# A change to a kernel

A Trainium2 kernel in Tile. Each change is traced through the code before it is run; then its result is given, and at the end why.

## The inputs

From the reference program:

~~~python
D_MODEL = 1024
BATCH = 1
SEQ = 1024
DEPTH = 1
CTX_LEN = 256
GRID_W = 64
HEAD_DIM = 128
N_HEADS_GDN = 4
N_HEADS_RET = 4
W_GDN = N_HEADS_GDN * HEAD_DIM
W_RET = N_HEADS_RET * HEAD_DIM
MIX_WIDTH = W_GDN + W_RET
IN_COLS = 4 * W_GDN + 4 * N_HEADS_GDN + 4 * W_RET
CONV_K = 5
CHUNK = 64
D_FF = ((8 * D_MODEL + 3 * 256 - 1) // (3 * 256)) * 256
ROPE_THETA = 10000.0
ROPE_SEQ_PAIRS = 16
ROPE_ROW_PAIRS = 24
ROPE_COL_PAIRS = 24
HALF = HEAD_DIM // 2
NORM_EPS = 1e-6
kernel_name = "hybrid_gdn_retention_dit_block"
_drawn_inputs = setup_inputs
def setup_inputs(seed: int = 0) -> dict:
    key = jax.random.key(seed)
    ks = jax.random.split(key, 19)
    f32 = jnp.float32
    def nrm(k, shape, scale):
        return scale * jax.random.normal(k, shape, f32)
    x = nrm(ks[0], (BATCH, SEQ, D_MODEL), 1.0)
    c = nrm(ks[1], (BATCH, D_MODEL), 1.0)
    ctx = nrm(ks[2], (BATCH, CTX_LEN, D_MODEL), 1.0)
    c_ctx = nrm(ks[3], (D_MODEL,), 1.0)
    ada_w = nrm(ks[4], (DEPTH, D_MODEL, 6 * D_MODEL), D_MODEL ** -0.5)
    ada_b = nrm(ks[5], (DEPTH, 6 * D_MODEL), 0.02)
    norm_mix_g = 1.0 + nrm(ks[6], (DEPTH, D_MODEL), 0.05)
    norm_ffn_g = 1.0 + nrm(ks[7], (DEPTH, D_MODEL), 0.05)
    w_in = nrm(ks[8], (DEPTH, D_MODEL, IN_COLS), D_MODEL ** -0.5)
    conv_w = nrm(ks[9], (DEPTH, CONV_K, 3 * W_GDN), CONV_K ** -0.5)
    gdn_a_log = jnp.log(jax.random.uniform(ks[10], (DEPTH, 2, N_HEADS_GDN), f32, 1.0, 16.0))
    dt = jnp.exp(jax.random.uniform(ks[11], (DEPTH, 2, N_HEADS_GDN), f32, math.log(1e-3), math.log(1e-1)))
    gdn_dt_bias = dt + jnp.log(-jnp.expm1(-dt))
    gdn_norm_g = 1.0 + nrm(ks[12], (DEPTH, HEAD_DIM), 0.05)
    heads = jnp.arange(N_HEADS_RET, dtype=f32)
    ret_decay_logit = jnp.log(2.0 ** (5.0 + heads) - 1.0) + nrm(ks[13], (DEPTH, 2, N_HEADS_RET), 0.01)
    ret_norm_g = 1.0 + nrm(ks[14], (DEPTH, HEAD_DIM), 0.05)
    w_out = nrm(ks[15], (DEPTH, MIX_WIDTH, D_MODEL), MIX_WIDTH ** -0.5)
    w_ffn_in = nrm(ks[16], (DEPTH, D_MODEL, 2 * D_FF), D_MODEL ** -0.5)
    w_ffn_out = nrm(ks[17], (DEPTH, D_FF, D_MODEL), D_FF ** -0.5)
    final_g = 1.0 + nrm(ks[18], (D_MODEL,), 0.05)
    return {"x": x, "c": c, "ctx": ctx, "c_ctx": c_ctx, "ada_w": ada_w, "ada_b": ada_b,
            "norm_mix_g": norm_mix_g, "norm_ffn_g": norm_ffn_g, "w_in": w_in, "conv_w": conv_w,
            "gdn_a_log": gdn_a_log, "gdn_dt_bias": gdn_dt_bias, "gdn_norm_g": gdn_norm_g,
            "ret_decay_logit": ret_decay_logit, "ret_norm_g": ret_norm_g, "w_out": w_out,
            "w_ffn_in": w_ffn_in, "w_ffn_out": w_ffn_out, "final_g": final_g}
def setup_inputs(seed=0):
    import zlib
    import numpy as np
    out = dict(_drawn_inputs(seed))
    spreads = {}
    factors = {'gdn_norm_g': 3.69, 'ret_norm_g': 3.294}
    for name, (base, spread) in spreads.items():
        noise = np.random.default_rng([zlib.crc32(name.encode()), seed]).standard_normal(out[name].shape)
        drawn = base * np.exp(spread * noise) if base else spread * noise
        out[name] = jnp.asarray(drawn.astype(out[name].dtype))
    for name, factor in factors.items():
        out[name] = (out[name] * factor).astype(out[name].dtype)
    return out
~~~

## The kernel

This version passes the check below. Parts that the changes do not touch are left out, as marked.

~~~python
from contextlib import ExitStack, nullcontext
from itertools import zip_longest
import numpy as np
import concourse.bass as bass
import concourse.tile as tile
from concourse import mybir
F32 = mybir.dt.float32
F32R = mybir.dt.float32r
I32 = mybir.dt.int32
AF = mybir.ActivationFunctionType
ALU = mybir.AluOpType
AX = mybir.AxisListType
PSUM = bass.MemoryType.PSUM
DRAM = bass.MemoryType.DRAM
P = 128
D = 1024
KT = D // P
NCTX = 256
NLAT = 1024
NTOK = NCTX + NLAT
TT = NTOK // P
LT = NLAT // P
H = 4
DFF = 2816
FT = DFF // P
EPS = 1e-6
NEG = -200.0
GROUPS = ["rv", "rk", "rq", "rg", "z"]
class Stop(Exception):
    pass
def build(nc, tc, ap, dbg=None, stop=None, marks=None):
    root = ExitStack()
    V, S, G, T, SY = nc.vector, nc.scalar, nc.gpsimd, nc.tensor, nc.sync
    def pool(name, bufs=1, side=None, space=None):
# ... lines 35 to 42 left out
        p = es.enter_context(tc.tile_pool(name=name, bufs=bufs, **kw))
# ... lines 44 to 47 left out
    def close(p):
        p_close.pop(id(p)).close()
    def dump(name, t):
        if dbg is not None and name in dbg:
            SY.dma_start(ap["dbg_" + name], t)
    def checkpoint(name):
        if dbg is not None:
            marks.append((name, int(nc.cur_bb.bb.instructions[-1].name.split("-")[-1])))
        if stop == name:
            raise Stop()
    def bc(a, shape, axis):
        return a.unsqueeze(axis).to_broadcast(shape)
    C = pool("consts")
    dr = pool("scratch", space=DRAM)
    PS = {}
    def banks(**tags):
        if PS:
            close(PS["pool"])
        PS.update(pool=pool("psum", space=PSUM), tags=tags)
    def bank(tag, name):
        return PS["pool"].tile([P, 512], F32, tag=tag, name=name, bufs=PS["tags"][tag])
    def bank_a(name):
        return bank("pa", name)
    def bank_b(name):
        return bank("pb", name)
    def bank_c(name):
        return bank("pc", name)
    EIGHT = ["pa", "pa", "pb", "pb", "pa", "pb", "pc", "pc"]
    def const(name, shape):
        t = C.tile(shape, F32, tag=name, name=name)
        S.dma_start(t, ap[name])
        return t
    def rsqrt(pl, x, n, tag):
        y = pl.tile([P, n], F32, tag=tag + "y", name=tag + "y")
        t = pl.tile([P, n], I32, tag=tag + "t", name=tag + "t")
        u = pl.tile([P, n], F32, tag=tag + "u", name=tag + "u")
        V.tensor_scalar(t, x.bitcast(I32), 1, None, ALU.logical_shift_right)
        V.tensor_scalar(y.bitcast(I32), t, -1, 0x5F3759DF, ALU.mult, ALU.add)
        for _ in range(3):
            V.tensor_tensor(u, y, y, ALU.mult)
            V.scalar_tensor_tensor(u, u, -0.5, x, ALU.mult, ALU.mult)
            V.scalar_tensor_tensor(y, u, 1.5, y, ALU.add, ALU.mult)
        return y
    def rsqrt_mean(pl, q, n, tag, num, x=None):
        s = pl.tile([P, n], F32, tag=tag + "s", name=tag + "s")
        y = pl.tile([P, n], F32, tag=tag + "y", name=tag + "y")
        u = pl.tile([P, n], F32, tag=tag + "u", name=tag + "u")
        if x is None:
            S.activation(s, q, AF.Sqrt, bias=epsb, scale=1.0 / num)
            x = pl.tile([P, n], F32, tag=tag + "x", name=tag + "x")
            V.tensor_scalar(x, q, -0.5 / num, -0.5 * EPS, ALU.mult, ALU.add)
# ... lines 99 to 110 left out
    def softplus(pl, x, n, tag):
        a = pl.tile([P, n], F32, tag=tag + "a", name=tag + "a")
        s = pl.tile([P, n], F32, tag=tag + "s", name=tag + "s")
        q = pl.tile([P, n], F32, tag=tag + "q", name=tag + "q")
        V.scalar_tensor_tensor(a, x, -1.0, x, ALU.mult, ALU.max)
        S.activation(a, a, AF.Exp, scale=-1.0)
# ... lines 117 to 128 left out
    try:
        cc = const("cc", [P, KT, 2])
        ident = const("ident", [P, P])
        ones = const("ones", [P, P])
# ... lines 133 to 135 left out
        epsb = C.tile([P, 1], F32, tag="epsb", name="epsb")
        V.memset(epsb, EPS)
        LH = pool("lh")
        hhi = LH.tile([P, KT, NTOK], F32R, tag="hhi", name="hhi")
        hlo = LH.tile([P, KT, NTOK], F32R, tag="hlo", name="hlo")
        W = pool("w", bufs=2)
        R1 = pool("r1", bufs=2)
        P0 = pool("p0", side="right")
        csl = C.tile([P, KT, 2], F32, tag="csl", name="csl")
# ... lines 145 to 147 left out
        def load_x(t, q=S):
            xx = P0.tile([P, D], F32, tag="xt", name="xt", bufs=6)
            q.dma_start(xx, ap["ctx"][t * P:(t + 1) * P, :] if t < 2 else ap["x"][(t - 2) * P:(t - 1) * P, :])
            xts[t] = xx
        XGROUPS = [[2,3],[4,5],[6,7,8,9],[0,1]]
        cs2 = C.tile([P, KT, 2, 2], F32R, tag="cs2", name="cs2")
        S.activation(cs2[:, :, 0, :], csl, AF.Copy)
        V.tensor_tensor(cs2[:, :, 1, :], csl, cs2[:, :, 0, :].bitcast(F32), ALU.subtract)
        for k in range(KT):
            for i in range(2):
                w = P0.tile([P, 1024], F32, tag="adaw", name="adaw", bufs=5)
                last_ada = SY.dma_start(w, ap["ada_w"][k * P:(k + 1) * P, i * 1024:(i + 1) * 1024]).ins
                whi = P0.tile([P, 1024], F32R, tag="adahi", name="adahi", bufs=3)
                wlo = P0.tile([P, 1024], F32R, tag="adalo", name="adalo", bufs=3)
# ... lines 162 to 174 left out
        for i in range(2):
            rows = P0.tile([4, 1024], F32, tag="adaw", name="rows", bufs=5)
# ... lines 177 to 181 left out
        ada = C.tile([P, 16, 2], F32, tag="adaT", name="adaT")
# ... lines 183 to 185 left out
        amix = C.tile([P, 2, KT], F32, tag="amix", name="amix")
        bmix = C.tile([P, 2, KT], F32, tag="bmix", name="bmix")
# ... lines 188 to 190 left out
        def modulate(src, k, j, sl):
            n = sl.stop - sl.start
            a, b = amix[:, j, k:k + 1], bmix[:, j, k:k + 1]
            S.activation(hhi[:, k, sl], src, AF.Identity, bias=b, scale=a)
            hf = P0.tile([P, 512], F32, tag="hf", name="hf", bufs=2)
            V.tensor_scalar(hf[:, :n], src, a, b, ALU.mult, ALU.add)
            (V if k%2 else G).tensor_tensor(hlo[:, k, sl], hf[:, :n], hhi[:, k, sl].bitcast(F32), ALU.subtract)
        for gi, grp in enumerate(XGROUPS):
# ... lines 199 to 203 left out
            ms = P0.tile([P, n], F32, tag="ms%d" % gi, name="ms")
            for i, t in enumerate(grp):
                junk = P0.tile([P, D], F32, tag="junk", name="junk", bufs=1)
# ... lines 207 to 212 left out
            if gi < 2:
                xnT = P0.tile([P, KT, 256], F32, tag="xnT%d" % gi, name="xnT%d" % gi)
# ... lines 215 to 229 left out
        R2 = pool("r2", bufs=2)
        W2 = pool("w2", bufs=2)
        RD = {"rk": 0, "rv": 1, "rq": 2, "rg": 3}
        rd = dr.tile([TT, P, 4, 512], F32, tag="rd", name="rd")
        zd = dr.tile([LT, P, 512], F32, tag="zd", name="zd")
        def split(raw, hi, lo, e):
            S.activation(hi, raw, AF.Copy)
            e.tensor_tensor(lo, raw, hi.bitcast(F32), ALU.subtract)
        ada2 = C.tile([P, 2, KT], F32, tag="ada2", name="ada2")
        grow = [dr.tile([1, D], F32, tag="grow%d" % i, name="grow%d" % i) for i in range(2)]
        def ada_rest(c, half):
            c0 = c * D + half * 512
            acc = R2.tile([P, 512], F32, tag="acc", name="acc", bufs=1)
            for k in range(KT):
                if k % 2 == 0:
                    w = R2.tile([P, 2, 512], F32, tag="adaw2", name="adaw2", bufs=2)
                    SY.dma_start(w, ap["ada_w"][k * P:(k + 2) * P, c0:c0 + 512].rearrange("(a p) n -> p a n", p=P))
                if k == 0:
                    V.tensor_scalar(acc, w[:, 0], csl[:, k, 0:1], None, ALU.mult)
                else:
                    V.scalar_tensor_tensor(acc, w[:, k % 2], csl[:, k, 0:1], acc, ALU.mult, ALU.add)
            ps = bank_b("gr")
            if c in (2, 5):
                row = R2.tile([1, 512], F32, tag="row", name="row", bufs=1)
                SY.dma_start(row, ap["adarow"][c0:c0 + 512].unsqueeze(0))
                T.matmul(ps[:1, :], ones[:, 0:1], acc, start=True, stop=True)
                V.tensor_tensor(row, row, ps[:1, :], ALU.add)
                SY.dma_start(grow[0 if c == 2 else 1][:, half * 512:(half + 1) * 512], row)
            else:
                for k in range(4):
                    T.matmul(ps[:, 2 * k:2 * k + 2], acc[:, k * P:(k + 1) * P], ones[:, 0:2], start=True, stop=True)
                ks = slice(half * 4, half * 4 + 4)
                o = ada2[:, c - 3, ks]
                V.tensor_tensor(o, ps[:, 0:8].rearrange("p (k t) -> p k t", t=2)[:, :, 0],
                                adab[:, 8 * c + 4 * half:8 * c + 4 * half + 4], ALU.add)
                if c == 4:
                    V.scalar_tensor_tensor(o, o, 1.0, gffn[:, ks], ALU.add, ALU.mult)
        def weights(src, shape, e, pl, q=S, after=None):
            raw = pl.tile([P] + shape, F32, tag="wraw", name="wraw")
            if after is None:
                q.dma_start(raw, src)
            else:
                with tc.issue_after(after):
                    q.dma_start(raw, src)
            hi = pl.tile([P] + shape, F32R, tag="whi", name="whi")
            lo = pl.tile([P] + shape, F32R, tag="wlo", name="wlo")
            split(raw, hi, lo, e)
            return hi, lo
        def token_major(g, tiles, finish, store, pl, q=S, after=None):
            w = [weights(ap["wt"][g, :, 4 * kh:4 * kh + 4, :], [4, 256], V, pl, q, after) for kh in range(2)]
            c0 = (g % 2) * 256
            for t in tiles:
# ... lines 282 to 288 left out
                res = R1.tile([P, 256], F32, tag="res", name="res")
# ... lines 290 to 293 left out
        def fin_rope(t, o, res):
            cos, sin = rope[:, t, 0:64], rope[:, t, 64:128]
            ra = R1.tile([P, 2, 2, 64], F32, tag="ra", name="ra")
            o4 = o.rearrange("p (h a d) -> p h a d", a=2, d=64)
            r4 = res.rearrange("p (h a d) -> p h a d", a=2, d=64)
            V.tensor_tensor(ra.rearrange("p h a d -> p (h a) d"), o.rearrange("p (g d) -> p g d", d=64),
                            bc(cos, [P, 4, 64], 1), ALU.mult)
            for a in range(2):
                V.tensor_tensor(r4[:, :, a, :], o4[:, :, 1 - a, :], bc(sin, [P, 2, 64], 1), ALU.mult)
            for a, op in ((0, ALU.subtract), (1, ALU.add)):
                G.tensor_tensor(r4[:, :, a, :], ra[:, :, a, :], r4[:, :, a, :], op)
        def fin_copy(t, o, res):
            S.activation(res, o, AF.Copy)
        def fin_gate(t, o, res):
            S.activation(res, o, AF.Silu)
        LAT, ALL = list(range(2, TT)), list(range(2, TT)) + [0, 1]
# ... lines 310 to 313 left out
        GS = pool("gs", side="right")
        sm = {n: GS.tile([P, TT * 8], F32, tag=n, name=n)
              for n in ("g", "G", "nG", "Gt", "neG", "gl", "beta", "ab", "kds")}
        nk = GS.tile([P, TT, H], F32, tag="nk", name="nk")
        nq = GS.tile([P, LT, H], F32, tag="nq", name="nq")
        cw = GS.tile([P, 12, 5], F32, tag="cw", name="cw")
        SY.dma_start(cw, ap["cw"])
        grow_d = dr.tile([TT * 8, P], F32, tag="grow_d", name="grow_d")
        sd = dr.tile([TT, P, 10, 512], F32, tag="sd", name="sd")
        kd = sd[:, :, 4, :].rearrange("t p (h j) -> t p h j", j=P)
        vd = sd[:, :, 5, :].rearrange("t p (h j) -> t p h j", j=P)
        qd = dr.tile([LT, P, H, P], F32, tag="qd", name="qd")
        def c8(t, d):
            return slice(t * 8 + d * 4, t * 8 + d * 4 + 4)
        AB = pool("ab", side="right")
        small = {}
        for n in ("alog", "dtb"):
            small[n] = AB.tile([P, 8], F32, tag=n, name=n)
            SY.dma_start(small[n], ap[n].partition_broadcast(P))
        tri = AB.tile([P, 2, P], F32, tag="tri", name="tri")
        SY.dma_start(tri, ap["tri"])
        CHUNKS = [(0, 256), (256, 512), (768, 512)]
        wabr = AB.tile([P, KT, 16], F32, tag="wabr", name="wabr")
        SY.dma_start(wabr, ap["wab"])
        wab = AB.tile([P, KT, 32], F32R, tag="wab", name="wab")
        split(wabr, wab[:, :, 0:16], wab[:, :, 16:32], V)
        abc = AB.tile([32, NTOK], F32, tag="abc", name="abc")
# ... lines 341 to 346 left out
        ps = bank_b("abT")
        for t in range(TT):
            T.transpose(ps[:, t * 32:(t + 1) * 32], abc[:, t * P:(t + 1) * P], ident[:32, :32])
        abT = AB.tile([P, TT, 32], F32, tag="abT", name="abT")
        V.tensor_copy(abT.rearrange("p t c -> p (t c)"), ps[:, :TT * 32])
        xa = AB.tile([P, TT, 16], F32, tag="xa", name="xa")
        V.tensor_tensor(xa, abT[:, :, 0:16], abT[:, :, 16:32], ALU.add)
        av = AB.tile([P, TT * 8], F32, tag="av", name="av")
        V.tensor_tensor(av.rearrange("p (t c) -> p t c", c=8), xa[:, :, 0:8],
                        bc(small["dtb"], [P, TT, 8], 1), ALU.add)
        nA = AB.tile([P, 8], F32, tag="nA", name="nA")
        S.activation(nA, small["alog"], AF.Exp)
        V.tensor_scalar(nA, nA, -1.0, None, ALU.mult)
        sp = softplus(AB, av, TT * 8, "sp")
# ... lines 361 to 366 left out
        ps = bank_b("G")
# ... lines 368 to 372 left out
            V.tensor_copy(sm["G"].rearrange("p (t d h) -> p t d h", d=2, h=4)[:, :, d, :],
                          ps[:, d * 40:(d + 1) * 40].rearrange("p (t h) -> p t h", h=4))
        V.tensor_copy(sm["Gt"], ps[:, 80:160])
        V.tensor_scalar(sm["nG"], sm["G"], -1.0, None, ALU.mult)
# ... lines 377 to 381 left out
        ps = bank_b("GT")
        T.transpose(ps[:80, :P], sm["G"], ident)
        gT = AB.tile([80, P], F32, tag="gT", name="gT")
# ... lines 385 to 387 left out
        CV = pool("cv", side="right")
        def conv_block(b, y, lat):
            whi, wlo = weights(ap["wg"][b], [KT, P], G if b % 2 else V, W)
            u = CV.tile([P, NTOK], F32, tag="u", name="u", bufs=2)
            for c0, n in (CHUNKS[1:] if lat else CHUNKS):
                ps = bank_c("b2")
                o = ps[:, :n]
                for k in range(KT):
                    hh, hl = hhi[:, k, c0:c0 + n], hlo[:, k, c0:c0 + n]
                    T.matmul(o, whi[:, k, :], hh, start=(k == 0), stop=False)
                    T.matmul(o, whi[:, k, :], hl, start=False, stop=False)
                    T.matmul(o, wlo[:, k, :], hh, start=False, stop=(k == KT - 1))
                S.activation(u[:, c0:c0 + n], o, AF.Copy)
                S.activation(y[:, c0:c0 + n], o, AF.Copy, scale=cw[:, b, 2:3])
            segs = [(NCTX, NLAT)] if lat else [(0, NCTX), (NCTX, NLAT)]
            for i, e in ((0, V), (1, V), (3, V), (4, V)):
                for s0, n in segs:
                    sh = i - 2
                    lo, hi = s0 + max(0, -sh), s0 + n - max(0, sh)
                    e.scalar_tensor_tensor(y[:, lo:hi], u[:, lo + sh:hi + sh], cw[:, b, i:i + 1], y[:, lo:hi],
                                           ALU.mult, ALU.add)
            a0 = NCTX if lat else 0
            S.activation(y[:, a0:], y[:, a0:], AF.Silu)
        def newy():
            return CV.tile([P, NTOK], F32, tag="y", name="y", bufs=3)
        a4, b4, kds4 = (sm[n].rearrange("p (t d h) -> p t d h", d=2, h=4) for n in ("ab", "beta", "kds"))
        def kstat(h, y):
            cut = ((0, 4), (4, 4), (8, 2))
            ps = [bank_b("kt") for _ in cut]
            kts = [R2.tile([P, 2, 4, P], F32, tag="kt", name="kt", bufs=3) for _ in cut]
            for (t0, n), pt, kt in zip(cut, ps, kts):
                for t in range(n):
                    T.transpose(pt[:, t * P:(t + 1) * P], y[:, (t0 + t) * P:(t0 + t + 1) * P], ident)
                for t in range(n):
                    S.activation(kt[:, 0, t], pt[:, t * P:(t + 1) * P], AF.Square, accum_out=nk[:, t0 + t, h:h + 1])
            V.tensor_scalar(nk[:, :, h], nk[:, :, h], EPS, None, ALU.add)
            rk2 = R2.tile([P, TT], F32, tag="rk2", name="rk2", bufs=2)
            V.reciprocal(rk2, nk[:, :, h])
            V.tensor_tensor(a4[:, :, :, h], b4[:, :, :, h], bc(rk2, [P, TT, 2], 2), ALU.mult)
            V.tensor_tensor(kds4[:, :, :, h], kds4[:, :, :, h], a4[:, :, :, h], ALU.mult)
            for (t0, n), pt, kt in zip(cut, ps, kts):
                dst = [sd[t0:t0 + n, :, 6 - 3 * d, h * P:(h + 1) * P].rearrange("t p j -> p t j") for d in range(2)]
                V.tensor_tensor(kt[:, 0, :n], pt[:, :n * P].rearrange("p (t j) -> p t j", j=P),
                                bc(kds4[:, t0:t0 + n, 0, h], [P, n, P], 2), ALU.mult)
                SY.dma_start(dst[0], kt[:, 0, :n])
                for t in range(n):
                    S.activation(kt[:, 1, t], pt[:, t * P:(t + 1) * P], AF.Copy, scale=kds4[:, t0 + t, 1, h:h + 1])
                S.dma_start(dst[1], kt[:, 1, :n])
        for h in range(H):
            y = newy()
# ... lines 438 to 441 left out
        def load(pl, src, tag, bufs, shape=(P, H, P)):
            x = pl.tile(list(shape), F32, tag=tag, name=tag, bufs=bufs)
            SY.dma_start(x, src)
            return x
# ... lines 446 to 450 left out
        for h in range(H):
            y = newy()
            conv_block(h, y, True)
            if h < 2:
                ada_rest(5, h)
            S.dma_start(qd[:, :, h, :].rearrange("t p j -> p t j"),
                        y[:, NCTX:].rearrange("p (t j) -> p t j", j=P))
        checkpoint("q")
        for g in (6, 7):
            token_major(g, LAT, fin_gate, S, W2, SY)
        checkpoint("rg")
        close(W2)
        close(R2)
        GP = pool("gp")
        GU = pool("gu")
        GI = pool("gi")
        BATCH = [[0,1,2,9],[3,8,4,7],[5,6]]
        where = {t: (b, c) for b, ch in enumerate(BATCH) for c, t in enumerate(ch)}
        un = [dr.tile([P, 2, len(ch) * H, P], F32, tag="un%d" % b, name="un%d" % b) for b, ch in enumerate(BATCH)]
        def pre(t):
            b, c = where[t]
            kc = load(GP, kd[t], "kc", 2)
            pk = bank_b("kk")
            for h in range(H):
                T.matmul(pk[:, h * P:(h + 1) * P], kc[:, h, :], kc[:, h, :], start=True, stop=True)
            if t >= 2:
                qc = load(GP, qd[t - 2], "qc", 2)
                pn = bank_b("qt")
                for h in range(H):
                    T.transpose(pn[:, h * P:(h + 1) * P], qc[:, h, :], ident)
                for h in range(H):
                    S.activation(pn[:, h * P:(h + 1) * P], pn[:, h * P:(h + 1) * P], AF.Square, accum_out=nq[:, t - 2, h:h + 1])
                pq = bank_b("kq")
                for h in range(H):
                    T.matmul(pq[:, h * P:(h + 1) * P], kc[:, h, :], qc[:, h, :], start=True, stop=True)
            for d in range(2):
                gw = GP.tile([P, H, P], F32, tag="gw", name="gw", bufs=2)
                SY.dma_start(gw.rearrange("p h i -> p (h i)"),
                             grow_d[c8(t, d), :].rearrange("a b -> (a b)").partition_broadcast(P))
                e = GP.tile([P, H, P], F32, tag="e", name="e", bufs=2)
                for h in range(H):
                    col = t * 8 + d * 4 + h
                    G.tensor_scalar(e[:, h, :], gw[:, h, :], sm["nG"][:, col:col + 1], 1.0, ALU.add, ALU.mult)
                sg = 1 if d == 0 else -1
                G.affine_select(out=e, in_=e, compare_op=ALU.is_ge, fill=NEG, base=0,
                                pattern=[[0, H], [sg, P]], channel_multiplier=-sg)
                S.activation(e, e, AF.Exp)
                if t >= 2:
                    sp = GP.tile([P, 2, H, P], F32, tag="sp", name="sp", bufs=2)
                ut = GU.tile([P, H, P], F32, tag="ut", name="ut", bufs=2)
                for h in range(H):
                    col = t * 8 + d * 4 + h
                    hs = slice(h * P, (h + 1) * P)
                    abc_ = sm["ab"][:, col:col + 1]
                    V.scalar_tensor_tensor(ut[:, h, :], pk[:, hs], abc_, e[:, h, :], ALU.mult, ALU.mult)
                    if t >= 2:
                        V.scalar_tensor_tensor(sp[:, 0, h, :], pq[:, hs], abc_, e[:, h, :], ALU.mult, ALU.mult)
                SY.dma_start(un[b][:, 1 - d, c * H:(c + 1) * H, :], ut)
                if t >= 2:
                    S.activation(gw, gw, AF.Exp)
                    G.tensor_tensor(sp[:, 1], gw, qc, ALU.mult)
                    SY.dma_start(sd[t, :, 8 - 8 * d:10 - 8 * d], sp.rearrange("p a h i -> p a (h i)"))
        q32 = [slice(32 * k, 32 * k + 32) for k in range(4)]
        xds = {}
        def invert(b):
# ... lines 516 to 518 left out
            xd = xds[b] = dr.tile([4 * nb, 1024], F32, tag="xd%d" % b, name="xd%d" % b)
            yr = GI.tile([P, 1024], F32, tag="yr", name="yr", bufs=1)
# ... lines 521 to 523 left out
            L = GI.tile([P, 1024], F32, tag="L", name="L", bufs=3)
            X = GI.tile([P, 1024], F32, tag="X", name="X", bufs=2)
# ... lines 526 to 530 left out
            for j in range(31):
                n = 31 - j
                tmp = GI.tile([P, 256], F32, tag="tmp%d" % b, name="tmp", bufs=2)
                t3 = tmp[:2 * nb, :n * (j + 1)].rearrange("p (i c) -> p i c", c=j + 1)
                sh = [2 * nb, n, j + 1]
                V.tensor_tensor(t3, bc(m(L)[:, j + 1:, j], sh, 2), bc(m(X)[:, j, :j + 1], sh, 1), ALU.mult)
                xs = m(X)[:, j + 1:, :j + 1]
                V.tensor_tensor(xs, xs, t3, ALU.subtract)
            XT = GI.tile([P, 1024], F32, tag="L", name="XT", bufs=3)
# ... lines 540 to 542 left out
        def blocks(b):
            nu = len(BATCH[b]) * H
            nb = 4 * nu
            def blk(dram, k):
                return dram.rearrange("(u b) (i j) -> b i u j", b=4, j=32)[k]
            uu = GM.tile([P, 2, len(BATCH[b]), H, P], F32, tag="U", name="U%d" % b, bufs=1)
            SY.dma_start(uu.rearrange("p e c h j -> p e (c h) j"), un[b])
            tt = GM.tile([P, 2, nu, 64], F32, tag="t64", name="t64", bufs=1)
# ... lines 551 to 556 left out
        def merge(b):
# ... lines 558 to 560 left out
            for d in range(2):
                u = ub[d].rearrange("p c h j -> p (c h) j")
                t = t64[d]
                xt1 = GM.tile([P, 16, 32], F32, tag="xt1", name="xt1", bufs=1)
                for p in range(2):
                    a, bb = (2 * p, 2 * p + 1) if d == 0 else (2 * p + 1, 2 * p)
                    ps = bank_b("m1")
                    ca = (a % 2) * 32
                    v3 = lambda sl: ps[sl, :nu * 32].rearrange("p (n j) -> p n j", j=32)
                    for n in range(nu):
                        T.matmul(ps[q[bb], n * 32:n * 32 + 32], u[q[a], n, q[bb]], t[q[a], n, ca:ca + 32],
                                 start=True, stop=True)
                    V.tensor_scalar(xt1[q[bb], :nu, :], v3(q[bb]), -1.0, None, ALU.mult)
                    for n in range(nu):
                        T.matmul(ps[q[a], n * 32:n * 32 + 32], xt1[q[bb], n, :], u[q[bb], n, q[bb]],
                                 start=True, stop=True)
                    S.activation(u[q[a], :, q[bb]], v3(q[a]), AF.Copy)
                    if p == d:
                        for n in range(nu):
                            T.matmul(ps[q[bb], n * 32:n * 32 + 32], u[q[bb], n, q[bb]], xt1[q[bb], n, :],
                                     start=True, stop=True)
                        S.activation(t[q[bb], :, ca:ca + 32], v3(q[bb]), AF.Copy)
            for d in range(2):
                u = ub[d].rearrange("p c h j -> p (c h) j")
                t = t64[d]
                A = slice(0, 64) if d == 0 else slice(64, 128)
                B = slice(64, 128) if d == 0 else slice(0, 64)
                for n0 in range(0, nu, 8):
                    ps = bank_b("m2")
                    v3 = lambda sl: ps[sl].rearrange("p (n j) -> p n j", j=64)
                    xt2 = GM.tile([P, 8, 64], F32, tag="xt2", name="xt2", bufs=1)
                    for n in range(8):
                        T.matmul(ps[B, n * 64:n * 64 + 64], u[A, n0 + n, B], t[A, n0 + n, :], start=True, stop=True)
                    V.tensor_scalar(xt2[B], v3(B), -1.0, None, ALU.mult)
                    for n in range(8):
                        T.matmul(ps[A, n * 64:n * 64 + 64], xt2[B, n, :], u[B, n0 + n, B], start=True, stop=True)
                    S.activation(u[A, n0:n0 + 8, B], v3(A), AF.Copy)
            for c, t in enumerate(BATCH[b]):
                S.dma_start(sd[t, :, 2:8:5], uu[:, :, c].rearrange("p e h j -> p e (h j)"))
            checkpoint("mrg%d" % b)
        def solve(b):
            for t in BATCH[b]:
                pre(t)
            checkpoint("pre%d" % b)
            invert(b)
            checkpoint("inv%d" % b)
        solve(0)
        solve(1)
        for h in range(H):
            y = newy()
            conv_block(8 + h, y, False)
            for t0, n in ((0, 2), (2, 4), (6, 4)):
                ps = bank_b("vT")
                for t in range(t0, t0 + n):
                    T.transpose(ps[:, (t - t0) * P:(t - t0 + 1) * P], y[:, t * P:(t + 1) * P], ident)
                vt = CV.tile([P, 4, P], F32, tag="vt", name="vt", bufs=1)
                for t in range(n):
                    S.activation(vt[:, t], ps[:, t * P:(t + 1) * P], AF.Copy, scale=sv3[:, t0 + t, h:h + 1])
                S.dma_start(vd[t0:t0 + n, :, h, :].rearrange("t p j -> p t j"), vt[:, :n])
        close(CV)
        checkpoint("v")
        RP = pool("rp", side="right")
        rope = RP.tile([P, TT, P], F32, tag="rope", name="rope")
        GM = pool("gm")
# ... lines 625 to 637 left out
        close(GI)
        close(GU)
        close(GP)
        SC = pool("sc", bufs=2, side="right")
        PK = pool("pk", side="right")
        dy = dr.tile([LT, P, D], F32, tag="dy", name="dy")
        O = SC.tile([P, LT, H, P], F32, tag="O", name="O", bufs=1)
# ... lines 645 to 647 left out
        def step(s, d):
            t = order[d][s]
            last = s == TT - 1
            n = 6 if t >= 2 else 4
            pk = load(PK, sd[t, :, 4:4 + n] if d == 0 else sd[t, :, 6 - n:6], "pk%d" % d, 2, (P, n, 512))
            unit = lambda i: pk[:, i if d == 0 else n - 1 - i]
            heads = lambda a: a.rearrange("p (h j) -> p h j", j=P)
            kc, vl = (unit(0), unit(1)) if d == 0 else (unit(1), unit(0))
            kc, vl, kl, Ut = heads(kc), heads(vl), unit(2), heads(unit(3))
            hsl = [slice(h * P, (h + 1) * P) for h in range(H)]
            cols = [slice(t * 8 + d * 4 + h, t * 8 + d * 4 + h + 1) for h in range(H)]
            old = st[d]
            if old is None:
                r = vl
            else:
                pr = bank("pb" if d == 0 else "pc", "kS")
                for h in range(H):
                    T.matmul(pr[:, hsl[h]], kc[:, h, :], old[:, h, :], start=True, stop=True)
                r = SC.tile([P, H, P], F32, tag="r", name="r")
                for h in range(H):
                    V.scalar_tensor_tensor(r[:, h, :], pr[:, hsl[h]], sm["neG"][:, cols[h]], vl[:, h, :],
                                           ALU.mult, ALU.add)
            yield
            pv = bank("pb" if d == 0 else "pc", "Tr")
            for h in range(H):
                T.matmul(pv[:, hsl[h]], Ut[:, h, :], r[:, h, :], start=True, stop=True)
            vn = SC.tile([P, H, P], F32, tag="vn", name="vn")
            S.activation(vn.rearrange("p h v -> p (h v)"), pv, AF.Copy)
            yield
            if not last:
                pu = bank("pb" if d == 0 else "pc", "up")
                for h in range(H):
                    T.matmul(pu[:, hsl[h]], kl[:, hsl[h]], vn[:, h, :], start=True, stop=True)
                ns = SC.tile([P, H, P], F32, tag="S%d" % d, name="S%d" % d)
                if old is None:
# ... lines 683 to 702 left out
        def gate(l):
            zg = load(SC, zd[l], "zg", 1, (P, 512))
            ssq = SC.tile([P, H], F32, tag="ssq", name="ssq")
            nqe = SC.tile([P, H], F32, tag="nqe", name="nqe")
            yo = SC.tile([P, H, P], F32, tag="yo", name="yo", bufs=2)
# ... lines 708 to 716 left out
        def steps(s):
            for _ in zip_longest(step(s, 0), step(s, 1)):
                pass
# ... lines 720 to 731 left out
        RT = pool("rt")
        rdl = RT.tile([P, 8], F32, tag="rdl", name="rdl")
        SY.dma_start(rdl, ap["rdl"].partition_broadcast(P))
        jcol = RT.tile([P, 2], F32, tag="jcol", name="jcol")
# ... lines 736 to 739 left out
        M = RT.tile([P, H, P], F32, tag="M", name="M")
        XI = [RT.tile([P, H, P], F32, tag="XI%d" % d, name="XI%d" % d) for d in range(2)]
        Z = RT.tile([P, 8], F32, tag="Z", name="Z")
        gch = RT.tile([P, 8], F32, tag="gch", name="gch")
        S.activation(gch, lg, AF.Exp, scale=float(P))
# ... lines 745 to 758 left out
        def rstate(d, kk, vv, prev, tag):
            kz = RT.tile([P, H, P], F32, tag="kz", name="kz", bufs=2)
# ... lines 761 to 765 left out
            ns = RT.tile([P, H, P], F32, tag=tag, name=tag, bufs=2 if tag == "Rf" else 1)
# ... lines 767 to 774 left out
        def backward(t, cur):
            if t >= 2:
                rb[t] = cur
            if t == 2:
                return None
            kv = load(RT, rd[t, :, 0:2], "pk", 3, (P, 2, 512))
            return rstate(1, kv[:, 0], kv[:, 1], cur, "Rb%d" % t if t != 1 else "Rf")
        def forward(t, cur):
            pk = load(RT, rd[t, :, 0:4 if t >= 2 else 2], "pk", 3, (P, 4 if t >= 2 else 2, 512))
            kk, vv = pk[:, 0], pk[:, 1]
            if t >= 2:
                qq, gt = pk[:, 2], pk[:, 3]
                qk = RT.tile([P, 4, H, P], F32, tag="qk", name="qk", bufs=2)
# ... lines 788 to 799 left out
                pm = RT.tile([P, H, P], F32, tag="pm", name="pm", bufs=2)
# ... lines 801 to 807 left out
                oc = RT.tile([P, H, P], F32, tag="oc", name="oc", bufs=2)
                S.activation(oc.rearrange("p h v -> p (h v)"), po, AF.Copy)
                bst = RT.tile([P, H, 6], F32, tag="bst", name="bst", bufs=2)
                mv = RT.tile([P, H, 2], F32, tag="mv", name="mv", bufs=2)
# ... lines 812 to 816 left out
                nm_ = RT.tile([P, H], F32, tag="nm", name="nm", bufs=2)
# ... lines 818 to 842 left out
        X = {n: H2.tile([P, 2, 4, 4, P], F32R, tag=n, name=n) for n in ("b11", "t2", "t1", "t3", "b21", "t4", "b22")}
        def xhi(n, q, k=slice(0, 4)):
            return X[n][:, 0, q, k, :]
        def xlo(n, q, k=slice(0, 4)):
            return X[n][:, 1, q, k, :]
        OR = pool("or", side="right")
        woraw = [OR.tile([P, 512], F32, tag="woraw%d" % i, name="woraw") for i in range(2)]
        gain = OR.tile([P, 2], F32, tag="gain", name="gain")
        g1r = OR.tile([P, D], F32, tag="g1r", name="g1r")
        OP = pool("op", bufs=2, side="right")
        OY = pool("oy", bufs=2, side="right")
        WO = pool("wo", side="right")
        S.dma_start(gain, ap["gains"])
        slabs = [X[n][:, i, 3].rearrange("p k t -> p (k t)") for n in X for i in range(2)]
        def wo_half(n):
            hi, lo, raws = [], [], [woraw[k % 2] for k in range(KT)]
            if n == 0:
                raws = [OP.tile([P, 4, P], F32, tag="hf", name="hf", bufs=4).rearrange("p k t -> p (k t)")
                        for _ in range(4)]
                for _ in range(2):
                    x1 = OP.tile([P, D], F32, tag="x1", name="x1", bufs=2)
                    raws += [x1[:, 0:512], x1[:, 512:1024]]
            for k in range(KT):
# ... lines 866 to 868 left out
                for x, nm in ((hi, "hi"), (lo, "lo")):
                    x.append(slabs.pop(0) if n and slabs else
                             WO.tile([P, 512], F32R, tag="wo%s%d%d" % (nm, n, k), name="wo" + nm, bufs=1))
# ... lines 872 to 875 left out
        dx1 = dr.tile([LT, P, D], F32, tag="dx1", name="dx1")
        SY.dma_start(g1r, grow[0][0].partition_broadcast(P))
        banks(pa=3, pb=2, pc=3)
        def op_y(l):
            yhi = OY.tile([P, KT, P], F32R, tag="yhi", name="yhi")
            ylo = OY.tile([P, KT, P], F32R, tag="ylo", name="ylo")
# ... lines 882 to 892 left out
            x1 = OP.tile([P, D], F32, tag="x1", name="x1", bufs=2)
            return yhi, ylo, xl, x1
        def op_mm(y, n):
            yhi, ylo, xl, x1 = y
            ns = slice(n * 512, (n + 1) * 512)
            ps = bank_a("op")
            for k in range(KT):
                T.matmul(ps, yhi[:, k, :], wo[n][0][k], start=(k == 0), stop=False)
                T.matmul(ps, yhi[:, k, :], wo[n][1][k], start=False, stop=False)
                T.matmul(ps, ylo[:, k, :], wo[n][0][k], start=False, stop=(k == KT - 1))
            V.tensor_tensor(x1[:, ns], ps, g1r[:, ns], ALU.mult)
            V.tensor_tensor(x1[:, ns], x1[:, ns], xl[:, ns], ALU.add)
        held = {}
        def op_norm(l, y, tr=("pc", "pc")):
            _, _, xl, x1 = y
            SY.dma_start(dx1[l], x1)
            ssx = OP.tile([P, 1], F32, tag="ssx", name="ssx")
# ... lines 910 to 914 left out
            for half in range(2):
                pt = bank(tr[half], "x1T")
                hf = OP.tile([P, 4, P], F32, tag="hf", name="hf", bufs=4)
# ... lines 918 to 930 left out
                def part(n, src):
                    S.activation(xhi(n, l % 4), src, AF.Copy)
                    e.tensor_tensor(xlo(n, l % 4), src, xhi(n, l % 4).bitcast(F32), ALU.subtract)
                def diff(n, r, p, q, op=ALU.subtract):
                    e.tensor_tensor(r, p, q, op)
                    part(n, r)
                if l < 4:
                    part("b11" if half == 0 else "b21", hf)
                elif half == 0:
                    held["t1"] = OP.tile([P, 4, P], F32, tag="hs", name="hs", bufs=1)
# ... lines 941 to 947 left out
        before = None
# ... lines 949 to 961 left out
        FW = pool("fw", bufs=2)
        raws = {}
        last_wfi = [None]
        def ffn_load(f):
            raws[f] = []
            for j in range(2):
                raw = FW.tile([P, KT, P], F32, tag="wraw", name="wraw", bufs=4)
                last_wfi[0] = SY.dma_start(raw, ap["wfi"][j * FT + f]).ins
                raws[f].append(raw)
# ... lines 971 to 975 left out
        FH = FT // 2
        ORDER = [j + h * FH for j in range(FH) for h in range(2)]
        ad = dr.tile([FH, P, 7, 512], F32, tag="ad", name="ad")
        wd = dr.tile([FH, P, 4, 512], F32, tag="wd", name="wd")
        AI = {"a11": 0, "s3": 1, "a12": 2, "a22": 3, "s1": 4, "s2": 5, "s4": 6}
        TI = {"t1": 0, "t2": 1, "t3": 2, "t4": 3}
        sums = {}
        def ffn_w(f, n):
# ... lines 984 to 988 left out
            if n in rule:
                p, q, op = rule[n]
                if n == "s2" and "s1" not in a:
                    a["s1"] = FW.tile([P, 4, P], F32, tag="ws", name="ws", bufs=4)
                    sums[f, "s1"] = a["s1"]
                    G.tensor_tensor(a["s1"], a["a21"], a["a22"], ALU.add)
                if (f, n) not in sums:
                    r = FW.tile([P, 4, P], F32, tag="ws", name="ws", bufs=4)
# ... lines 997 to 1001 left out
            hi = FW.tile([P, 4, P], F32R, tag="whi", name="whi", bufs=5)
            lo = FW.tile([P, 4, P], F32R, tag="wlo", name="wlo", bufs=5)
            split(src, hi, lo, V)
            return hi, lo
        PROD = {1: ("a11", "b11", "a"), 2: ("a12", "b21", "a"), 3: ("s4", "b22", "c"), 4: ("a22", "t4", "b"),
                5: ("s1", "t1", "c"), 6: ("s2", "t2", "b"), 7: ("s3", "t3", "b")}
        pss, tmp = {}, {}
        def tmp_of(tag, bufs=1):
            return FW.tile([P, 512], F32, tag=tag, name=tag, bufs=bufs)
# ... lines 1011 to 1023 left out
        def combine(f, i):
# ... lines 1025 to 1036 left out
            elif i == 2:
                tmp[f, "act"] = FV.tile([P, NLAT], F32, tag="act", name="act", bufs=3)
# ... lines 1039 to 1051 left out
        def act_sums(j, p, q):
            a11, a21, a12, a22 = p[:, 0:512], p[:, 512:1024], q[:, 0:512], q[:, 512:1024]
            e = G if j == FH - 1 else SY
            e.dma_start(ad[j, :, 2:4], q)
            c = G if j == FH - 1 else G
            sx = FV.tile([P, 3, 512], F32, tag="sx", name="sx", bufs=1)
            c.tensor_tensor(sx[:, 0], a21, a22, ALU.add)
            c.tensor_tensor(sx[:, 1], sx[:, 0], a11, ALU.subtract)
            c.tensor_tensor(a21, a11, a21, ALU.subtract)
            e.dma_start(ad[j, :, 0:2], p)
            c.tensor_tensor(sx[:, 2], a12, sx[:, 1], ALU.subtract)
            e.dma_start(ad[j, :, 4:7], sx)
        def w_sums(j):
            w0 = FS.tile([P, D], F32, tag="w0", name="w0")
            SY.dma_start(w0, ap["wfo"][j * P:(j + 1) * P, :])
            w1 = FS.tile([P, D], F32, tag="w1", name="w1")
            SY.dma_start(w1, ap["wfo"][(j + FH) * P:(j + FH + 1) * P, :])
            b11, b12, b21, b22 = w0[:, 0:512], w0[:, 512:1024], w1[:, 0:512], w1[:, 512:1024]
            tw = FS.tile([P, 4, 512], F32, tag="tw", name="tw")
            G.tensor_tensor(tw[:, 0], b12, b11, ALU.subtract)
            G.tensor_tensor(tw[:, 1], b22, tw[:, 0], ALU.subtract)
            G.tensor_tensor(tw[:, 2], b22, b12, ALU.subtract)
            G.tensor_tensor(tw[:, 3], b21, tw[:, 1], ALU.subtract)
            SY.dma_start(wd[j], tw)
        for i in (1, 2, 5, 6, 7, 4, 3):
# ... lines 1077 to 1080 left out
            if i == 6:
                close(OP)
                close(OR)
                FV = pool("fv", bufs=2)
                for f in ORDER[:2]:
                    combine(f, 2)
        FS = pool("fs", side="right")
# ... lines 1088 to 1096 left out
        FE = pool("fe", side="right")
# ... lines 1098 to 1101 left out
        def fo_load(i, js, slot, raws, after=None):
# ... lines 1103 to 1118 left out
        def slot_of(pl, i, n):
            return [pl.tile([P, n, 512], F32R, tag="%s%d" % (nm, i), name=nm, bufs=1) for nm in ("whi", "wlo", "ahi", "alo")]
        def raw_of(pl, n):
            return [pl.tile([P, n, 512], F32, tag=nm, name=nm, bufs=2) for nm in ("raw", "ar")]
        w = {}
        fo_load(1, [0], slot_of(FE, 0, 1), raw_of(FE, 1), last_wfi[0])
        for j in range(1, 4):
            slot = [FW.tile([P, 4, P], F32R, tag=tag, name=nm, bufs=5).rearrange("p (o k) t -> p o (k t)", o=1)
# ... lines 1127 to 1129 left out
        def products(m, order):
            g = PROD2[m][2]
            for i, j in order:
                whi, wlo, ahi, alo = w[m, j]
                ts = slice(i * P, (i + 1) * P)
                kw = {} if m in (1, 6, 5) else {"skip_group_check": True}
                T.matmul(po[g][i], ahi[:, ts], whi, start=(j == 0 and not kw), stop=False, **kw)
                T.matmul(po[g][i], ahi[:, ts], wlo, start=False, stop=False, **kw)
                T.matmul(po[g][i], alo[:, ts], whi, start=False, stop=(j == FH - 1), **kw)
# ... lines 1139 to 1142 left out
        FO = pool("fo", bufs=1, side="right")
        NSLOT = 6
        nslot = 0
        xo = [FO.tile([P, 2, 512], F32, tag="xo%d" % l, name="xo") for l in range(LT)]
        sq = [FO.tile([P, 2], F32, tag="sq%d" % l, name="sq") for l in range(LT)]
        x1s = {}
        g2r = FO.tile([P, 2, 512], F32, tag="g2r", name="g2r")
        fgr = FO.tile([P, 2, 512], F32, tag="fgr", name="fgr")
        def late(out, src):
            with tc.issue_after(last_raw[0]):
                SY.dma_start(out, src)
        def residual(i, h, n, ps, part):
            o = xo[4 * h + i]
            V.tensor_tensor(o[:, n], ps, part, ALU.add) if part is not None else None
            V.tensor_tensor(o[:, n], ps if part is None else o[:, n], g2r[:, n], ALU.mult)
            V.tensor_tensor(o[:, n], o[:, n], x1s[h, i][:, n], ALU.add)
            square(i, h, n)
        def square(i, h, n):
            l = 4 * h + i
            junk = FO.tile([P, 512], F32, tag="junk", name="junk")
            S.activation(junk, xo[l][:, n], AF.Square, accum_out=sq[l][:, n:n + 1])
        def load_x1(h):
            for i in range(4):
                x1s[h, i] = FO.tile([P, 2, 512], F32, tag="x1%d" % i, name="x1")
                late(x1s[h, i], dx1[4 * h + i].rearrange("p (n c) -> p n c", n=2))
        def finish(i, h):
            l = 4 * h + i
            ssx = FO.tile([P, 1], F32, tag="ssx", name="ssx", bufs=4)
            V.tensor_tensor(ssx, sq[l][:, 0:1], sq[l][:, 1:2], ALU.add)
            rs = rsqrt_mean(FO, ssx, 1, "r%d" % i, D)
            G.tensor_tensor(xo[l][:, 0], xo[l][:, 0], fgr[:, 0], ALU.mult)
            for n in range(2):
                if n == 0:
                    S.activation(xo[l][:, 0], xo[l][:, 0], AF.Copy, scale=rs)
                else:
                    V.scalar_tensor_tensor(xo[l][:, n], xo[l][:, n], rs, fgr[:, n], ALU.mult, ALU.mult)
                SY.dma_start(ap["out"][l * P:(l + 1) * P, n * 512:(n + 1) * 512], xo[l][:, n])
# ... lines 1180 to 1234 left out
def _tables():
# ... lines 1236 to 1238 left out
    col = np.tile(np.arange(64, dtype=np.float32), n // 64)
# ... lines 1240 to 1243 left out
    def ang(pos, npairs):
        f = (np.float32(10000.0) ** (-np.arange(npairs, dtype=np.float32) / np.float32(npairs))).astype(np.float32)
        return pos[:, None] * f[None, :]
# ... lines 1247 to 1273 left out
    col = {"z": 1536, "rq": 2064, "rk": 2576, "rv": 3088, "rg": 3600}
# ... lines 1275 to 1289 left out
def kernel(**inputs):
    import concourse.bacc as bacc
    from concourse.bass_utils import run_bass_kernel_spmd
    nc = bacc.Bacc("TRN2", target_bir_lowering=False, num_devices=1)
    arrays = prepare(inputs)
    aps = {n: nc.dram_tensor(n, a.shape, mybir.dt.from_np(a.dtype), kind="ExternalInput").ap()
           for n, a in arrays.items()}
    aps["out"] = nc.dram_tensor("out", (NLAT, D), F32, kind="ExternalOutput").ap()
    with tile.TileContext(nc, schedule_with_timeline_sim=True) as tc:
        build(nc, tc, aps)
    r = run_bass_kernel_spmd(nc, [arrays], core_ids=[0])
    return np.asarray(r.results[0]["out"]).reshape(1, NLAT, D)
~~~

## The check

Each version is built for the chip and then run in the instruction-level simulator with its race detector on. The run must end, and the outputs must be finite and agree with the reference within bounds. A version can fail by a data race, a semaphore race, a deadlock, NaN or inf, wrong values, a read of memory that it has not written, or a refusal by the build. The simulator fills memory that was never written with NaN and refuses most reads of bytes that still belong to an earlier tile. Tile gives a tile its slot at its first write; tiles of one tag take their slots in the order in which the code first writes them, while other ready work may be reordered; a deadlock over slots is found when the kernel is built.

## Change 1, to the kernel above

~~~diff
--- before.py
+++ after.py
@@ -453,6 +453,12 @@
             conv_block(h, y, True)
             if h < 2:
                 ada_rest(5, h)
+            qsq = R2.tile([P, 2, 4, P], F32, tag="kt", name="qsq", bufs=3).rearrange("p a t j -> p (a t j)")
+            S.activation(qsq, y[:, NCTX:], AF.Square)
+            ps = bank_b("nq")
+            for t in range(LT):
+                T.matmul(ps[:, 2 * t:2 * t + 2], qsq[:, t * P:(t + 1) * P], ones[:, 0:2], start=True, stop=True)
+            V.tensor_copy(nq[:, :, h], ps[:, 0:2 * LT].rearrange("p (t c) -> p t c", c=2)[:, :, 0])
             S.dma_start(qd[:, :, h, :].rearrange("t p j -> p t j"),
                         y[:, NCTX:].rearrange("p (t j) -> p t j", j=P))
         checkpoint("q")
@@ -475,11 +481,6 @@
                 T.matmul(pk[:, h * P:(h + 1) * P], kc[:, h, :], kc[:, h, :], start=True, stop=True)
             if t >= 2:
                 qc = load(GP, qd[t - 2], "qc", 2)
-                pn = bank_b("qt")
-                for h in range(H):
-                    T.transpose(pn[:, h * P:(h + 1) * P], qc[:, h, :], ident)
-                for h in range(H):
-                    S.activation(pn[:, h * P:(h + 1) * P], pn[:, h * P:(h + 1) * P], AF.Square, accum_out=nq[:, t - 2, h:h + 1])
                 pq = bank_b("kq")
                 for h in range(H):
                     T.matmul(pq[:, h * P:(h + 1) * P], kc[:, h, :], qc[:, h, :], start=True, stop=True)
@@ -488,23 +489,19 @@
                 SY.dma_start(gw.rearrange("p h i -> p (h i)"),
                              grow_d[c8(t, d), :].rearrange("a b -> (a b)").partition_broadcast(P))
                 e = GP.tile([P, H, P], F32, tag="e", name="e", bufs=2)
+                ab = bc(sm["ab"][:, c8(t, d)], [P, H, P], 2)
                 for h in range(H):
                     col = t * 8 + d * 4 + h
-                    G.tensor_scalar(e[:, h, :], gw[:, h, :], sm["nG"][:, col:col + 1], 1.0, ALU.add, ALU.mult)
+                    S.activation(e[:, h, :], gw[:, h, :], AF.Exp, bias=sm["nG"][:, col:col + 1])
                 sg = 1 if d == 0 else -1
-                G.affine_select(out=e, in_=e, compare_op=ALU.is_ge, fill=NEG, base=0,
+                G.affine_select(out=e, in_=e, compare_op=ALU.is_ge, fill=0.0, base=0,
                                 pattern=[[0, H], [sg, P]], channel_multiplier=-sg)
-                S.activation(e, e, AF.Exp)
+                G.tensor_tensor(e, e, ab, ALU.mult)
+                ut = GU.tile([P, H, P], F32, tag="ut", name="ut", bufs=2)
+                V.tensor_tensor(ut, pk.rearrange("p (h i) -> p h i", i=P), e, ALU.mult)
                 if t >= 2:
                     sp = GP.tile([P, 2, H, P], F32, tag="sp", name="sp", bufs=2)
-                ut = GU.tile([P, H, P], F32, tag="ut", name="ut", bufs=2)
-                for h in range(H):
-                    col = t * 8 + d * 4 + h
-                    hs = slice(h * P, (h + 1) * P)
-                    abc_ = sm["ab"][:, col:col + 1]
-                    V.scalar_tensor_tensor(ut[:, h, :], pk[:, hs], abc_, e[:, h, :], ALU.mult, ALU.mult)
-                    if t >= 2:
-                        V.scalar_tensor_tensor(sp[:, 0, h, :], pq[:, hs], abc_, e[:, h, :], ALU.mult, ALU.mult)
+                    V.tensor_tensor(sp[:, 0], pq.rearrange("p (h i) -> p h i", i=P), e, ALU.mult)
                 SY.dma_start(un[b][:, 1 - d, c * H:(c + 1) * H, :], ut)
                 if t >= 2:
                     S.activation(gw, gw, AF.Exp)
@@ -613,7 +610,7 @@
                 ps = bank_b("vT")
                 for t in range(t0, t0 + n):
                     T.transpose(ps[:, (t - t0) * P:(t - t0 + 1) * P], y[:, t * P:(t + 1) * P], ident)
-                vt = CV.tile([P, 4, P], F32, tag="vt", name="vt", bufs=1)
+                vt = CV.tile([P, 4, P], F32, tag="vt", name="vt", bufs=3)
                 for t in range(n):
                     S.activation(vt[:, t], ps[:, t * P:(t + 1) * P], AF.Copy, scale=sv3[:, t0 + t, h:h + 1])
                 S.dma_start(vd[t0:t0 + n, :, h, :].rearrange("t p j -> p t j"), vt[:, :n])
~~~

### Trace

1. Hunks in order.
 - q loop: adds `qsq` (pool R2, tag `kt`, 3 slots, [128,1024] fp32, 4096 bytes per partition), a Square on ScalarE, one `pb` bank, eight matmuls against `ones`, and a VectorE copy to `nq[:, :, h]`.
 - `pre`, norms: removes bank `qt`, four transposes and four in-place PSUM Squares with `accum_out=nq`.
 - `pre`, decay: `e` becomes Exp(gw + nG) per head, then `affine_select` with fill 0.0, then a GpSimd product with a broadcast of `sm["ab"]`. `ut` and `sp[:, 0]` become whole-tile products.
 - v loop: `vt` goes from 1 slot to 3, at 2048 bytes each.

2. Does `qsq` hold the right elements? `y[:, NCTX:]` is [128, 1280-256] = [128,1024], channels on partitions and tokens free. The `qsq` tile [P,2,4,P] flattens to 1024, so the shapes agree. The Silu writes `y[:, a0:]` with a0 = 256 for lat=True, and only those columns are read. `qsq` is wholly written before the matmuls.

3. Is the norm the same quantity? For t=0, lhsT is `qsq[:, 0:128]` and rhs is `ones[:, 0:2]`, so the output is [128 tokens, 2], each column the sum over channels. It lands in columns 0:2. t=3 goes to 6:8 and t=7 to 14:16. The copy rearranges 16 columns to [P,8,2] and takes c=0, giving [128,8], the shape of `nq[:, :, h]`. The removed code transposed `qc` (channels, tokens) to tokens on partitions and summed squares over channels into `nq[:, t - 2, h:h + 1]`. The latent index and the partition meaning match.

4. Do eight `start=True` matmuls in one bank spoil each other? The Trainium skill's PSUM page says a first matmul clears the written bits of the bank over the quadrants, not its data. Each group here is one matmul, with nothing accumulated afterwards, so earlier columns keep their values. The copy reads columns 0:16, all written. VectorE may read PSUM, and its output is in SBUF.

5. Can the slots lock? At h=0, `ada_rest(5,0)` takes a `pb` bank and finishes with it before `nq` asks for one. At h=2 and 3 no ada bank is used. The `kt` tiles of `kstat` end with stores that depend on nothing in this loop. Successive `qsq` tiles end with matmuls whose only other needs are `ones` and a bank. That order has no cycle. R2 closes after the last `qsq` reader in program order, and Tile orders its reuse. `nq` is in GS, allocated earlier, and is now written before `solve(0)`. The only removed waits belonged to the `qt` bank and its readers.

6. Is the broadcast legal and correctly indexed? `c8(t, d)` for t=0, d=0 is 0:4. For t=5, d=1 it is 44:48. For t=9, d=1 it is 76:80, the end of 80 columns. `bc(..., [P, H, P], 2)` turns [P,4] into [P,4,1] and repeats it over 128. Head h therefore receives column t*8+d*4+h, exactly the old `abc_`. GpSimd sees only SBUF operands. The bytes of `sm["ab"]` receive their final k factor in `kstat`, in the k loop before `pre`.

7. VectorE products: `pk` as [P,4,128] times `e` has one PSUM input and one SBUF input, with fp32 output to SBUF. `pq` for t>=2 is the same, into `sp[:, 0]`. For t=0 and 1 neither `pq` nor `sp` is named. `ut` is allocated before `sp` now, in another pool, so neither tag changes its order.

8. What range reaches the new Exp? Formerly `affine_select` put NEG=-200 on the discarded triangle and Exp came after. Now Exp sees gw + nG = G_i - G_j on both triangles. In the kept one (d=0, i>=j) G falls with i, so the argument is at most 0. In the discarded one it is positive, up to the decay summed over nearly 128 tokens. At j=i it is 0. At j=127, i=0 it is the decay summed over 127 tokens. d=1 mirrors this.

9. How large is that sum? The decay per token is exp(a_log) times softplus(x + dt_bias). `gdn_a_log` is the log of a uniform draw from 1 to 16. `dt` is log-uniform from 0.001 to 0.1. With the bias the inverse softplus of dt and x of standard deviation a little above 1 (unit projection of a modulated row), the mean softplus is about 2*dt. fp32 exp overflows above about 88.7, which is 0.7 per token over 127 tokens. That needs A*dt near 0.35: A=12 with dt=0.03 reaches it, and A=8.5 with dt=0.04 does. Roughly one column in five does so, and there are eight direction-head columns over ten chunks. At least one overflow is likely, though the draw itself is not known here. The lines producing `g` are partly left out, but `nA = -exp(alog)`, `softplus` and their operands are printed.

10. Does the inf survive? `affine_select(... fill=0.0 ...)` replaces the discarded entries, and as a selection it does not multiply them. The product with `ab` comes after, so 0*inf is not formed. The kept values equal the old ones, and exp(-200) was already 0 in fp32. The final output would stay finite and right. Yet `e` itself holds inf between the ScalarE write and the selection, and GpSimd reads it as input. The old order avoided precisely this value.

11. `gw` is exponentiated in place only after the four reads that build `e`; Tile keeps that write after them. Its argument G is non-positive, so it stays finite.

12. `vt` with three slots: each is written for n tiles and stored for n tiles (`vt[:, :n]`, n=2 or 4), so no unwritten part is read. It grows by 4096 bytes per partition. The total cannot be formed, since `pool` and several tiles are left out.

13. Weighing: the norms, indices, banks and operand rules hold. The remaining fault is the unmasked Exp, which probably makes inf on the way for a strongly decaying head. The selection removes it before any output, so a pass stays well possible if only outputs are tested. The forecast leans to inf being met at ScalarE's Exp in `pre`, with the vt space as a lesser doubt.

Verdict before the run: it produces NaN or inf (chance of passing: 46 in 100).

### Result

The version produced NaN or inf.

~~~text
NonfiniteError: dt.float32@gw_3017_set+128:[[512, 128], [1, 128]]_acted has 4377 nonfinite elements, 26.715087890625%
~~~

## Trying a fix

Steps 8, 9 and 13 found this fault: `gw` at +128 is head 1's Exp in `pre`, and 4377 of its 128x128 results are nonfinite. The discarded triangle must be masked before Exp, with a fill that stays far negative after `nG` is added.

~~~diff
--- before.py
+++ after.py
@@ -491,10 +491,10 @@
                 e = GP.tile([P, H, P], F32, tag="e", name="e", bufs=2)
                 ab = bc(sm["ab"][:, c8(t, d)], [P, H, P], 2)
+                sg = 1 if d == 0 else -1
+                G.affine_select(out=e, in_=gw, compare_op=ALU.is_ge, fill=-30000.0, base=0,
+                                pattern=[[0, H], [sg, P]], channel_multiplier=-sg)
                 for h in range(H):
                     col = t * 8 + d * 4 + h
-                    S.activation(e[:, h, :], gw[:, h, :], AF.Exp, bias=sm["nG"][:, col:col + 1])
-                sg = 1 if d == 0 else -1
-                G.affine_select(out=e, in_=e, compare_op=ALU.is_ge, fill=0.0, base=0,
-                                pattern=[[0, H], [sg, P]], channel_multiplier=-sg)
+                    S.activation(e[:, h, :], e[:, h, :], AF.Exp, bias=sm["nG"][:, col:col + 1])
                 G.tensor_tensor(e, e, ab, ALU.mult)
                 ut = GU.tile([P, H, P], F32, tag="ut", name="ut", bufs=2)
~~~

The selection now copies kept `gw` values into `e` and puts -30000 elsewhere; Exp with bias `nG` then gives 0 there, and at most about 1 in the kept triangle. A fill of -200 could still overflow once `nG` passes 288. No space is added, and `gw` is still exponentiated afterwards. Wrong values or a race in the later products, which the stop hid, remain the lesser risk. Chance of passing: 88 in 100.

The patched version passed the check.

The run confirms that masking before the fused Exp clears the nonfinite stop, and that the norm, product and `vt` hunks pass together; none was tested alone, and the patched version was not run on a chip. This cures the fault. The "must" of the try is too strong: a clamp of the argument at 0 before Exp would bound it too. The whole-tile products and fused bias stay. What is given up is selecting after Exp: ScalarE's Exp now waits for GpSimd's selection. No other printed line needs mending.

## Why change 1 failed

A nonfinite result of an activation on ScalarE fails the check even where a later selection masks it; the rule comes from the message. Before the change, -200 was filled in after the bias add and before Exp, so no bias could lift it. On a chip, `fill=0.0` should replace every inf before the product with `ab`, so likely only the checker objects; that was not run.

The trace in hindsight. The forecast was right, by the right cause; steps 8 to 10 decided it. Recounts agree: 0.7 times 127 is 88.9, `c8(9, 1)` is 76:80, and the `vt` growth is 4096 bytes. Step 9 rested on a guess about the draw and on partly left-out lines for `g`. The result settles it: pairs 35 or more tokens apart number 4371, close to the nonfinite count, so that head's decay is likely about 2.5 per token, far above the step's threshold. The open point of step 13, whether only outputs are tested, is settled too: an inf from ScalarE's Exp that is masked later does count. The doubt over `vt` space in steps 12 and 13 closes, since the patched version keeps `bufs=3` and passes. Step 5 is too broad on the removed waits: three slots for `vt` also drop the wait of each `vt` tile for the store of the tile just before it.

To carry over. When a change moves a mask from before a function that can overflow to after it, bound the function's argument on the discarded entries with the real inputs; if a bias moves past the mask, recheck that the fill value outweighs it.
